# A change to a kernel

A Trainium2 kernel in raw Bass. Each change is traced through the code before it is run; then its result is given, and at the end why.

## The inputs

From the reference program:

~~~python
D_MODEL = 1024
BATCH = 1
SEQ = 256
DEPTH = 1
N_MEM = 256
EPS = 1e-6
GLA_HEADS = 4
GLA_DK = D_MODEL // 16
GLA_DV = D_MODEL // 8
GLA_RANK = 16
GLA_GATE_NORMALIZER = 16.0
GLA_CHUNK = 64
MOBA_HEADS = 4
MOBA_DH = D_MODEL // 16
MOBA_BLOCK = 256
MOBA_TOPK = 3
MOBA_QBLOCK = 128
MEM_HEADS = 4
MEM_DH = D_MODEL // 16
GLA_QK_W = GLA_HEADS * GLA_DK
GLA_V_W = GLA_HEADS * GLA_DV
MOBA_W = MOBA_HEADS * MOBA_DH
MEM_W = MEM_HEADS * MEM_DH
D_MIX = GLA_V_W + MOBA_W + MEM_W
IN_SPLITS = (GLA_QK_W, GLA_QK_W, GLA_V_W, GLA_V_W, GLA_RANK, MOBA_W, MOBA_W, MOBA_W, MEM_W)
D_IN = sum(IN_SPLITS)
N_GROUPS = 4
EXPERTS_PER_GROUP = 8
N_EXPERTS = N_GROUPS * EXPERTS_PER_GROUP
MOE_TOPK = 2
MOE_FF = D_MODEL // 2
MOE_BLOCK = 128
DEPTH_2 = 2
N_MIXERS = 2
N_ATTN_LAYERS = (DEPTH_2 + 1) // 2
N_SSM_LAYERS = DEPTH_2 // 2
HEAD_DIM = 64
N_HEADS = D_MODEL // (2 * HEAD_DIM)
Q_BLOCK = 128
REL_BUCKETS = 32
REL_MAX_DIST = 128
GROUP_CH = 16
GROUPS = D_MODEL // GROUP_CH
SSM_STATE = 64
def setup_inputs(seed=0):
    out = dict(first_inputs(seed))
    for name, value in second_inputs(seed + 1).items():
        if name != "x":
            out[name + "_2"] = value
    return out
def setup_inputs(seed=0):
    import zlib
    import numpy as np
    out = dict(_drawn_inputs(seed))
    spreads = {}
    factors = {'mem_norm_g': 8.0,
     'gla_out_norm_g': 22.44,
     'moba_q_norm_g': 31.181,
     'moba_k_norm_g': 27.407,
     'mem_q_norm_g': 8.0,
     'mem_k_norm_g': 8.0,
     'b_router_group': 51.615,
     'b_router_expert': 24.718,
     'ssm_lam_re_2': 200.0,
     'ssm_c_re_2': 123.528,
     'ssm_c_im_2': 124.536,
     'ssm_b_glu_2': 64.0,
     'b_gla_gk': 3.259,
     'ffn_norm_g': 7.601,
     'attn_subln_g_2': 43.768,
     'ssm_lam_im_2': 33.328,
     'ssm_log_dt_2': 37.248,
     'ssm_b_re_2': 45.736,
     'ssm_b_im_2': 45.584,
     'norm_g_2': 8.0,
     'attn_lam_2': 8.0,
     'rel_bias_2': 5.897,
     'ple_w_gate_2': 3.753}
    for name, (base, spread) in spreads.items():
        noise = np.random.default_rng([zlib.crc32(name.encode()), seed]).standard_normal(out[name].shape)
        drawn = base * np.exp(spread * noise) if base else spread * noise
        out[name] = jnp.asarray(drawn.astype(out[name].dtype))
    for name, factor in factors.items():
        out[name] = (out[name] * factor).astype(out[name].dtype)
    return out
~~~

## The kernel

This version passes the check below. Parts that the changes do not touch are left out, as marked.

~~~python
import math
from collections import namedtuple
from contextlib import ExitStack
import numpy as np
import concourse.bass as bass
from concourse import mybir
F32 = mybir.dt.float32
U32 = mybir.dt.uint32
I32 = mybir.dt.int32
F32R = mybir.dt.float32r
ALU = mybir.AluOpType
ACT = mybir.ActivationFunctionType
AX = mybir.AxisListType
T = 256
# ... lines 15 to 17 left out
SCR = 23500
# ... lines 19 to 47 left out
    def up(self):
        self.n += 1
        return 1
class Order:
    def __init__(self):
        self.place = {}
    def then(self, *names):
        for name in names:
            assert name not in self.place, name
            self.place[name] = len(self.place)
    def __call__(self, *name):
        return self.place[name if len(name) > 1 else name[0]]
class Scr:
    def __init__(self, t, size, at=0):
        self.t, self.size, self.at = t, size, at
    def get(self, *shape):
        n = int(np.prod(shape))
        ap = self.t[:, self.at:self.at + n]
        self.at += n
        assert self.at <= self.size, self.at
        if len(shape) == 2:
            ap = ap.rearrange("p (a b) -> p a b", a=shape[0])
        elif len(shape) == 3:
# ... lines 71 to 83 stand in the diff
).split()
Sems = namedtuple("Sems", SIGNALS)
MUL, ADD, SUB, MAX, MIN = ALU.mult, ALU.add, ALU.subtract, ALU.max, ALU.min
# ... lines 87 to 91 left out
def program(nc, A, out):
    with ExitStack() as ctx:
        def sb(name, shape, dt=F32):
            return ctx.enter_context(nc.sbuf_tensor(name, shape, dt))
# ... lines 96 to 98 left out
        xT = sb("xT", [128, 8, T])
        hT = sb("hT", [128, 8, T])
        sq = sb("sq", [128, 8, T])
        small = sb("small", [128, NSC])
        cst = sb("cst", [128, NCC])
        rstd = sb("rstd", [128, 2, 2 * T])
        flag = sb("flag", [1, 1], I32)
        acc = ctx.enter_context(nc.psum_tensor("acc", [128, 4, 512], F32))
        wkt = [ctx.enter_context(nc.psum_tensor(f"wk{i}", [128, 512], F32)) for i in range(4)]
        acc3 = acc[:, :, :].rearrange("p b (h t) -> p (b h) t", t=T)
        def area(n, *tensors):
            with ExitStack() as c:
                return [c.enter_context(nc.sbuf_tensor(f"{name}{n}", shape, dt)) for name, shape, dt in tensors]
# ... lines 112 to 114 left out
        def cs(name, a=0, b=None):
            x, y = CCOL[name]
            return cst[:, x + a:(y if b is None else x + b)]
        def ng(i, g):
            return sm("norm_g", (i * 8 + g) * 8, (i * 8 + g + 1) * 8)
        def bc(ap, n):
            return ap.rearrange("p (o t) -> p o t", o=1).broadcast_to([128, n, ap.shape[-1]])
        def acc_tile(k):
            return acc[:, k // 2, (k % 2) * T:(k % 2 + 1) * T]
        def pair(b):
            return b[:, :].rearrange("p (a t) -> p a t", a=2)
        def by_k(w, n=8):
            return w.rearrange("p (k n) -> p k n", k=n)
# ... lines 128 to 133 left out
        V, C, G = Own(s.vec), Own(s.scl), Own(s.gps)
        K = Order()
        norms = Order()
# ... lines 137 to 145 stand in the diff
            n = len(units)
            units[name] = (n, src, ncols)
            gone[n] = after if isinstance(after, list) else [after]
        def tile(name):
            n, _, ncols = units[name]
            return ring[:, n % NSLOT, 0:ncols]
# ... lines 152 to 154 left out
        def bank_in(e, k):
            if k >= 4:
                e.wait_ge(freed[k % 4], k // 4)
            return wkt[k % 4]
        def bank_out(e, k):
            e.wait_ge(s.filled, k + 1)
# ... lines 161 to 175 stand in the diff
            e.wait_ge(s.sq, squares(name) + 1)
            b = bank_in(e, k)
            for i, g in enumerate(groups):
                for j in g:
                    m = e.matmul(b[:, i * T:(i + 1) * T], ones, sq[:, j, :], start=j == g[0], stop=j == g[-1])
            m.then_inc(s.filled, 1)
        def root(e, name, n=1):
            k = K("norm", name)
            b = bank_out(e, k)
            e.activation(rstd[:, norms(name) % 2, 0:n * T], b[:, 0:n * T], ACT.Sqrt, bias=cs("eps")).then_inc(freed[k % 4], 1)
        def inverse(e, name, n=1):
            bank_read(e, K("norm", name))
            row = rstd[:, norms(name) % 2, 0:n * T]
            e.reciprocal(row, row).then_inc(s.vec, V.up())
            e.wait_ge(s.vec, V.n)
            return [row[:, i * T:(i + 1) * T] for i in range(n)]
# ... lines 192 to 208 stand in the diff
            b = bank_in(e, k)
            for i in range(8):
                m = e.matmul(b[:, 0:256], lhs[:, i, q * 128:(q + 1) * 128], w[:, i, :], start=i == 0, stop=i == 7)
            m.then_inc(s.filled, 1)
        scr1, = area("_mix", ("scr", [128, SCR], F32))
        S1 = Scr(scr1, SCR)
        mix = S1.get(8, T)
# ... lines 216 to 252 left out
        for x, src, u in (("mbq", "u_in", 6), ("mbk", "u_in", 7)):
# ... lines 254 to 258 left out
        for x, src, u in (("mq", "u_in", 8), ("mk", "u_mem", 0)):
# ... lines 260 to 267 left out
        def attend_pe(e, a):
            for pr in range(2):
                bo = acc[:, pr, 0:T]
                for j in range(2):
# ... lines 272 to 281 left out
                    for kt in range(2):
                        for q in range(2):
                            m = e.transpose(b[:, kt * T + q * 128:kt * T + (q + 1) * 128], Sb[h % 3][:, q, kt * 128:(kt + 1) * 128],
                                            cs("ident"))
# ... lines 286 to 292 stand in the diff
        def attend_dve(e, a, bias):
            for h in range(4):
                S, t = Sb[h % 3], st[h % 3]
                b3 = pair(bank_out(e, K("S", a, h)))
                if bias is None:
                    e.tensor_scalar(S, b3, 0.125, None, MUL).then_inc(freed[K("S", a, h) % 4], 1)
# ... lines 299 to 388 left out
        def mixer_pe(e):
            e.wait_ge(s.ld_cst, 16)
            e.wait_ge(s.ld_small, 16)
            sums(e, "mem", cs("onesD"), [range(8)])
# ... lines 393 to 399 stand in the diff
            m.then_inc(s.filled, 1)
# ... lines 401 to 479 left out
        def mixer_dve(e):
            e.wait_ge(s.ld_cst, 16)
            e.wait_ge(s.ld_small, 16)
            e.memset(qz, 0.0).then_inc(s.vec, V.up())
            e.memset(ATm, 0.0).then_inc(s.vec, V.up())
# ... lines 485 to 491 stand in the diff
                m = e.tensor_scalar(cum[:, j, :], b[:, j * T:(j + 1) * T], sm("b_gk", j, j + 1), 0.0, ADD, MIN)
            m.then_inc(s.gl_in, 1)
            e.wait_ge(s.gl, 1)
            e.tensor_tensor(gl, cum, gl, SUB).then_inc(s.vec, V.up())
# ... lines 496 to 556 left out
            for q in range(2):
                b = bank_out(e, K("mv", q))
                for h in range(4):
                    o = 64 * (h % 2)
# ... lines 561 to 568 stand in the diff
        scr2, WS, Xp, MH, gtail, shift = area(
# ... lines 570 to 572 left out
        L = S2.get(2, 36)
# ... lines 574 to 586 left out
        gm, goh, gex, gsum = R[:, :, 0:1], R[:, :, 1:5], R[:, :, 5:9], R[:, :, 9:10]
# ... lines 588 to 594 stand in the diff
# ... lines 595 to 648 left out
        def down_pe(e, u):
# ... lines 650 to 652 left out
            for t in range(2):
# ... lines 654 to 656 left out
                for hf in range(2):
                    for z in range(2):
                        m = e.matmul(wkt[2 + hf][:, :], MH[:, u % 2, t, :], w[:, z, hf * 512:(hf + 1) * 512],
# ... lines 660 to 668 stand in the diff
                for k in range(8):
                    m = e.matmul(b[:, q * 36:(q + 1) * 36], hT[:, k, q * 128:(q + 1) * 128], wr[:, k, :], start=k == 0, stop=k == 7)
            m.then_inc(s.filled, 1)
# ... lines 672 to 788 left out
        def y_tail(e, x, hf):
# ... lines 790 to 793 left out
            e.activation(ysm[x // 2 % 2][hi, hf * 512:(hf + 1) * 512], wkt[2 + hf][lo, :], ACT.Copy).then_inc(s.m_yl, 1)
        def y_add(e, x, hf):
            hi, _ = side(2 * x)
            y = ysm[x // 2 % 2][hi, hf * 512:(hf + 1) * 512]
# ... lines 798 to 805 stand in the diff
# ... lines 806 to 968 left out
        def late_sp(e):
            e.wait_ge(s.flag, 1)
            v = e.value_load(flag[0:1, 0:1])
            with e.If(v != 0):
# ... lines 973 to 979 stand in the diff
                    e.dma_start(b_tile(n), A["u_moe"][n]).then_inc(b_landed[(n + branch_at) % NSLOT], 16)
                e.wait_ge(s.b_end, 1)
        def late_pe(e):
# ... lines 983 to 991 left out
# ... lines 992 to 998 stand in the diff
# ... lines 999 to 1018 left out
        def late_act(e):
            e.wait_ge(s.flag, 1)
            v = e.value_load(flag[0:1, 0:1])
            with e.If(v != 0):
                for f in range(NU):
# ... lines 1024 to 1027 left out
                    if f % 4 == 0:
# ... lines 1029 to 1032 left out
                        e.activation(cb[x % 2], b[:, 0:T], ACT.Copy).then_inc(b_freed[row_use(x) % 4], 1)
                e.wait_ge(s.b_end, 1)
        def late_dve(e):
# ... lines 1036 to 1042 stand in the diff
                    x = f // 4
                    if f % 4 == 0:
                        if x >= 2:
                            e.wait_ge(s.b_filled, row_use(x - 2) + 1)
                        e.tensor_copy(GT_[x % 2][0:32, 0:128], cs("ident", x, x + 1)[0:32, :].broadcast_to([32, 128])).then_inc(s.b_pick, 1)
# ... lines 1048 to 1057 left out
                e.wait_ge(s.b_dn, NU)
# ... lines 1059 to 1066 stand in the diff
            norms.then(("ffn", c))
# ... lines 1068 to 1071 left out
            K.then(("norm", ("ffn_out", c)))
# ... lines 1073 to 1103 stand in the diff
                e.activation(DN[:, f % 3, 0, :], w[:, 2048:3072], ACT.Copy).then_inc(s.f_dh, 1)
            else:
# ... lines 1106 to 1134 stand in the diff
                e.wait_ge(s.f_g, n + 1)
# ... lines 1136 to 1138 left out
                    e.wait_ge(s.f_dn, c * (NF - 1) + f - 1)
# ... lines 1140 to 1150 stand in the diff
                e.wait_ge(s.f_dl, n + 1)
# ... lines 1152 to 1158 left out
            k_ = K("norm", ("ffn", c))
            bsq = bank_in(e, k_)
            for f in range(NF):
# ... lines 1162 to 1164 left out
                for k in range(8):
                    if f == 0:
                        e.wait_ge(s.f_xs, 8 * c + k + 1)
                        m = e.matmul(bsq[:, 0:T], cs("onesD"), sq[:, k, :], start=k == 0, stop=k == 7)
                        if k == 7:
                            m.then_inc(s.filled, 1)
# ... lines 1171 to 1193 stand in the diff
                if f == 0:
                    row, = inverse(e, ("ffn", c))
# ... lines 1196 to 1202 left out
                e.tensor_tensor(U_, b[:, T:2 * T], row, MUL).then_inc(freed[k % 4], 1)
# ... lines 1204 to 1206 left out
                e.wait_ge(s.f_hh, n + 1)
# ... lines 1208 to 1279 stand in the diff
        o2 = S3.get(8, T)
# ... lines 1281 to 1285 left out
        lm = [S3.get(2), S3.get(2)]
# ... lines 1287 to 1293 stand in the diff
                load(("qk", u), A["u_qkv"][u], 2048, (s.filled, K("qk", u) + 1))
# ... lines 1295 to 1302 left out
            for c in range(4):
                load(("o", c), A["u_o"][c], 2048, (s.o2, c + 1))
# ... lines 1305 to 1313 stand in the diff
            e.wait_ge(s.lamt, 1)
# ... lines 1315 to 1326 left out
            for h in range(8):
# ... lines 1328 to 1350 left out
                e.activation(o2[:, h, :], b[:, 0:T], ACT.Copy).then_inc(freed[k % 4], 1)
            for p in range(4):
                bank_read(e, K("O2", 2 * p + 1))
                square(e, ("o2", p), o2[:, 2 * p:2 * p + 2, :], 2)
# ... lines 1355 to 1371 stand in the diff
                    token_major(e, K("V", c, q), by_k(tile(("V", c))), hT, q)
# ... lines 1373 to 1403 left out
            for c in range(4):
                arrived(e, ("o", c))
                w = by_k(tile(("o", c)))
                for k in range(8):
                    for d in range(2 * c, 2 * c + 2):
# ... lines 1409 to 1418 stand in the diff
            lv = sm("lamv").rearrange("p (a b n) -> p a b n", a=2, b=2)
            e.tensor_tensor(lamt, lv[:, :, 0, :], lv[:, :, 1, :], MUL).then_inc(s.vec, V.up())
            e.wait_ge(s.vec, V.n)
            e.tensor_reduce(lam[:, 0:2], lamt, AX.X, ADD).then_inc(s.lamt, 1)
# ... lines 1423 to 1452 left out
            e.tensor_scalar(g, g, 1.0 - (0.8 - 0.6), None, MUL).then_inc(s.vec, V.up())
            e.wait_ge(s.vec, V.n)
            for p in range(4):
                rows = inverse(e, ("o2", p), 2)
# ... lines 1457 to 1467 stand in the diff
        Cre, Cim, Cx, Cy = (S4.get(32, 32) for _ in range(4))
        th, nn, tmpa = ([S4.get(T) for _ in range(2)] for _ in range(3))
        tab = [S4.get(2, T) for _ in range(3)]
        pr, pq, ww = ([S4.get(2, T) for _ in range(2)] for _ in range(3))
        md = [S4.get(4, T) for _ in range(3)]
        zz = S4.get(8, T)
# ... lines 1474 to 1487 stand in the diff
            e.activation(tmp, f, ACT.Abs).then_inc(s.scl, C.up())
            e.activation(s_out, f, ACT.Sin, scale=TWO_PI * (1 - 1e-7))
            e.wait_ge(s.scl, C.n)
            e.activation(c_out, tmp, ACT.Sin, scale=-TWO_PI, bias=cs("halfpi")).then_inc(done, 1)
        def tables_act(e, i):
            if i >= 3:
                e.wait_ge(s.W, i - 2)
# ... lines 1495 to 1504 stand in the diff
            e.activation(r_, tB, ACT.Exp).then_inc(s.rx, 1)
            e.wait_ge(s.fr, 1)
# ... lines 1507 to 1511 left out
            for u in range(4):
# ... lines 1513 to 1515 left out
                    bank_read(e, K("val", u - 1))
# ... lines 1517 to 1525 stand in the diff
            for a, Bt in enumerate((Bre, Bim)):
# ... lines 1527 to 1536 stand in the diff
            e.wait_ge(s.ssB, 1)
            for i in range(NS):
# ... lines 1539 to 1542 left out
                dst = acc[rr, k // 2, (k % 2) * T:(k % 2 + 1) * T]
# ... lines 1544 to 1547 left out
            for u in range(4):
                arrived(e, ("gate", u))
# ... lines 1550 to 1556 stand in the diff
                e.wait_ge(s.vec, V.n)
            def tables(i):
                ph, th_, nn_ = phi[:, i:i + 1], th[i % 2], nn[i % 2]
                own(e.tensor_scalar(nn_, cs("tvec"), ph, MAGIC, MUL, ADD))
                own(e.tensor_scalar(nn_, nn_, MAGIC, None, SUB))
# ... lines 1562 to 1569 stand in the diff
            e.wait_ge(s.rx, 1)
# ... lines 1571 to 1628 left out
            for u in range(4):
# ... lines 1630 to 1632 left out
                for j in range(2):
                    c = 2 * u + j
# ... lines 1635 to 1647 stand in the diff
# ... lines 1648 to 1686 left out
        def _(e):
# ... lines 1688 to 1695 left out
# ... lines 1696 to 1704 stand in the diff
# ... lines 1705 to 1715 left out
        def _(e):
# ... lines 1717 to 1727 left out
    K, N = w.shape
    return np.ascontiguousarray(w.reshape(K // 128, 128, N).transpose(1, 0, 2).reshape(128, -1))
def _glu_units(wg, wu, wd):
    n, _, F = wg.shape
# ... lines 1732 to 1739 left out
    gu = np.stack([w.reshape(n, 8, 128, 2, 256).transpose(0, 3, 2, 1, 4) for w in (wg, wu)], 4)
    gu = gu.reshape(2 * n, 128, 4096)
    dn = wd.reshape(n, 2, 2, 128, 1024).transpose(0, 1, 3, 2, 4).reshape(2 * n, 128, 2048)
# ... lines 1743 to 1804 left out
    a["u_ple"] = np.stack([c([_ktile(f["ple_w_gate_2"][i][:, h:h + 256]),
                              _ktile(f["ple_w_proj_2"][i][:, h:h + 256])], 1)
                           for i in range(2) for h in range(0, 1024, 256)])
# ... lines 1808 to 1837 left out
        src = f[k][0].reshape(8, 4, 2, 64, 16).transpose(0, 1, 2, 4, 3)
# ... lines 1839 to 1843 left out
        src = f[k][0].reshape(32, 2, 16, 64).transpose(0, 1, 3, 2)
# ... lines 1845 to 1849 left out
def kernel(**inputs):
# ... lines 1851 to 1856 left out
    arrays, A = {}, {}
    for name, a in lay.items():
        arrays[f"in_{name}"] = a
        A[name] = nc.dram_tensor(f"in_{name}", a.shape, _mybir.dt.from_np(a.dtype), kind="ExternalInput").ap()
    for name in ("sBre", "sBim"):
        A[name] = A[name].rearrange("p (a b) -> p a b", a=8)
    for name in ("sCre", "sCim"):
        A[name] = A[name].rearrange("p (a b) -> p a b", a=32)
    A["mbias"] = A["mbias"].rearrange("p (a b) -> p a b", a=4)
    A["rscratch"] = nc.dram_tensor("rscratch", (16, 512), F32, kind="Internal").ap()
# ... lines 1867 to 1871 left out
~~~

## The check

Each version is built for the chip and then run in the instruction-level simulator with its race detector on. The run must end, and the outputs must be finite and agree with the reference within bounds. A version can fail by a data race, a semaphore race, a deadlock, NaN or inf, wrong values, a read of memory that it has not written, or a refusal by the build. The simulator fills memory that was never written with NaN and refuses most reads of bytes that still belong to an earlier tile.

## Change 1, to the kernel above

~~~diff
--- before.py
+++ after.py
@@ -71,13 +71,13 @@
             ap = ap.rearrange("p (a b c) -> p a b c", a=shape[0], b=shape[1])
         return ap
 SIGNALS = (
-    "ld_x ld_cst ld_small ld_mem ld_mb ld_p ld_ssm fin x_out vec scl gps fence "
-    "filled acc_full acc_free sq sqk h x_new "
+    "ld_x ld_cst ld_small ld_mem ld_mb ld_p ld_ssm fin vec scl gps left_pe left_act left_dve left_pool "
+    "filled acc_full acc_free sq sqk gk h x_new "
     "E gl_in gl cum expN glc expE mixed vz S P attn "
     "logits gex gexd e2 e2d M flag late h2 sel m_hi m_lo m_used m_gl m_fold m_sil m_act m_tr m_mh m_mhl "
     "m_yl m_y m_gat m_xh m_xl m_gt m_G m_comb m_shift "
     "f_gh f_gl f_dh f_dl f_xh f_xl f_xs f_g f_s f_p f_hh f_hl f_dn f_as "
-    "sig ple "
+    "ple_y "
     "rvec rv lamt lame zq q2 kf V S2 P2 o2 o2n "
     "dtx tB rx fr sn ssB tab th md W drive y_ gelu "
     "b_filled b_cT b_pick b_row b_sil b_hid b_dn b_end"
@@ -137,9 +137,18 @@
         squares = Order()
         fulls = Order()
         fulls.then("gla", ("att", 0, 0), ("att", 0, 1), ("att", 1, 0), ("att", 1, 1), *[("ffn", c) for c in range(4)])
-        accs = Order()
-        accs.then("gla", ("att", 0, 0), ("att", 0, 1), ("att", 1, 0), ("att", 1, 1), "mix", "moe", ("ffn", 0), "o",
-                  ("ffn", 1), ("ple", 0), ("ffn", 2), "ssm", ("ffn", 3), ("ple", 1))
+        x_at = Order()
+        x_at.then("mix", ("ffn", 0), "o", ("ffn", 1), ("ple", 0), ("ffn", 2), "ssm", ("ffn", 3), ("ple", 1))
+        sq_at = Order()
+        sq_at.then("ffn", ("ffn_out", 0), "qkv", "o_out", ("ffn_out", 1), ("ple", 0), ("ple_out", 0), ("ffn_out", 2), "ssm", "z",
+                   ("ffn_out", 3), ("ple", 1), ("ple_out", 1))
+        g_at = Order()
+        g_at.then(("ffn_out", 0), "o_out", ("ffn_out", 1), ("ple_out", 0), ("ffn_out", 2), "z", ("ffn_out", 3), ("ple_out", 1))
+        gave = {"moe": (s.x_new, 4), ("ffn", 0): (s.acc_free, 6)}
+        for n, name in enumerate((("att", 0, 0), ("att", 0, 1), ("att", 1, 0), ("att", 1, 1), "mix")):
+            gave[name] = (s.acc_free, n + 1)
+        for n, name in enumerate(("o", ("ffn", 1), ("ple", 0), ("ffn", 2), "ssm", ("ffn", 3), ("ple", 1))):
+            gave[name] = (s.gk, 4 * n + 4)
         units = {}
         gone = {}
         def load(name, src, ncols, after):
@@ -161,15 +170,22 @@
             return wkt[k % 4]
         def bank_read(e, k):
             e.wait_ge(freed[k % 4], k // 4 + 1)
-        def acc_in(e, *name):
-            if accs(*name):
-                e.wait_ge(s.acc_free, accs(*name))
+        def acc_in(e, name):
+            if name in gave:
+                e.wait_ge(*gave[name])
         def acc_out(e, *name):
             e.wait_ge(s.acc_full, fulls(*name) + 1)
+        def leave(e):
+            e.drain().then_inc({nc.tensor: s.left_pe, nc.scalar: s.left_act, nc.vector: s.left_dve, nc.gpsimd: s.left_pool}[e], 1)
+        def enter(e, n):
+            for x in (s.left_pe, s.left_act, s.left_dve, s.left_pool):
+                e.wait_ge(x, n)
         def fence(e, n):
-            e.drain().then_inc(s.fence, 1)
-            e.wait_ge(s.fence, 4 * n)
+            leave(e)
+            enter(e, n)
         def square(e, name, src, n=8):
+            if squares(name):
+                e.wait_ge(s.filled, K("norm", list(squares.place)[squares(name) - 1]) + 1)
             e.activation(sq[:, 0:n, :], src, ACT.Square).then_inc(s.sq, 1)
         def sums(e, name, ones, groups):
             k = K("norm", name)
@@ -192,17 +208,57 @@
         def scaled(e, name, dst, src, g):
             row, = inverse(e, name)
             for k in range(8):
-                m = e.scalar_tensor_tensor(out=dst[:, k, :], in0=src[:, k, :], scalar=g[:, k:k + 1], in1=row, op0=MUL, op1=MUL)
-            m.then_inc(s.h, 1)
+                e.scalar_tensor_tensor(out=dst[:, k, :], in0=src[:, k, :], scalar=g[:, k:k + 1], in1=row, op0=MUL, op1=MUL).then_inc(s.h, 1)
+        def h_tile(e, name, k=7):
+            e.wait_ge(s.h, 8 * h_at[name] + k + 1)
+        def x_pair(e, name, j):
+            e.wait_ge(s.x_new, 4 * x_at(name) + j + 1)
+        def squares_act(e, name, after):
+            for j in range(4):
+                x_pair(e, after, j)
+                e.activation(sq[:, 2 * j:2 * j + 2, :], xT[:, 2 * j:2 * j + 2, :], ACT.Square).then_inc(s.sqk, 1)
+        def sums_pe(e, name):
+            k = K("norm", name)
+            b = bank_in(e, k)
+            for j in range(4):
+                e.wait_ge(s.sqk, 4 * sq_at(name) + j + 1)
+                for i in range(2 * j, 2 * j + 2):
+                    m = e.matmul(b[:, 0:T], cs("onesD"), sq[:, i, :], start=i == 0, stop=i == 7)
+            m.then_inc(s.filled, 1)
+        def add_act(e, name, src, g, ready):
+            for j in range(4):
+                ready(j)
+                e.activation(sq[:, 2 * j:2 * j + 2, :], src[:, 2 * j:2 * j + 2, :], ACT.Square).then_inc(s.sqk, 1)
+            for k in range(8):
+                m = e.activation(hT[:, k, :], src[:, k, :], ACT.Copy, scale=g[:, k:k + 1])
+                if k % 2:
+                    m.then_inc(s.gk, 1)
+            root(e, name)
+        def add_dve(e, name, share=1.0):
+            row, = inverse(e, name)
+            def plus(j):
+                e.wait_ge(s.vec, done[j])
+                e.tensor_tensor(xT[:, 2 * j:2 * j + 2, :], xT[:, 2 * j:2 * j + 2, :], sq[:, 2 * j:2 * j + 2, :], ADD).then_inc(s.x_new, 1)
+            done = []
+            for j in range(4):
+                e.wait_ge(s.gk, 4 * g_at(name) + j + 1)
+                e.scalar_tensor_tensor(out=sq[:, 2 * j:2 * j + 2, :], in0=hT[:, 2 * j:2 * j + 2, :], scalar=share, in1=bc(row, 2),
+                                       op0=MUL, op1=MUL).then_inc(s.vec, V.up())
+                done.append(V.n)
+                if j:
+                    plus(j - 1)
+            plus(3)
         for name in ("mem", "attn"):
             squares.then(name)
             norms.then(name)
             K.then(("norm", name))
-        h_at = {"mem": 1, "attn": 2, "ffn": 3, "qkv": 4, ("ple", 0): 5, "ssm": 6, ("ple", 1): 7}
-        def feature_major(e, k, w, rhs, n=2):
+        h_at = {"mem": 0, "attn": 1, "ffn": 2, "qkv": 3, ("ple", 0): 4, "ssm": 5, ("ple", 1): 6}
+        def feature_major(e, k, w, rhs, n=2, new=None):
             b = bank_in(e, k)
             for j in range(n):
                 for i in range(8):
+                    if new and j == 0:
+                        h_tile(e, new, i)
                     m = e.matmul(b[:, j * T:(j + 1) * T], w[:, i, j * 128:(j + 1) * 128], rhs[:, i, :], start=i == 0, stop=i == 7)
             m.then_inc(s.filled, 1)
         def token_major(e, k, w, lhs, q):
@@ -286,7 +342,7 @@
                     m.then_inc(s.filled, 1)
                     bank_read(e, k)
                     if j == 0:
-                        acc_in(e, "att", a, pr)
+                        acc_in(e, ("att", a, pr))
                     for kt in range(2):
                         m = e.matmul(bo, vz[:, kt, h, :], pT[h % 2][:, kt, :], start=j == 0 and kt == 0, stop=j == 1 and kt == 1)
                     m.then_inc(s.attn, 1) if j == 0 else m.then_inc(s.acc_full, 1)
@@ -393,7 +449,7 @@
             sums(e, "attn", cs("onesD"), [range(8)])
             arrived(e, "q")
             w0 = by_k(tile("q"))
-            e.wait_ge(s.h, h_at["attn"])
+            h_tile(e, "attn")
             b = bank_in(e, K("lr"))
             for k in range(8):
                 m = e.matmul(b[0:16, 0:T], w0[:, k, 256:272], hT[:, k, :], start=k == 0, stop=k == 7)
@@ -485,7 +541,7 @@
             e.wait_ge(s.ld_mem, 16)
             scaled(e, "mem", mh, hT, sm("mem_g"))
             e.wait_ge(s.ld_x, 16)
-            e.wait_ge(s.h, h_at["mem"])
+            h_tile(e, "mem")
             scaled(e, "attn", hT, xT, sm("attn_g"))
             b = bank_out(e, K("gk"))
             for j in range(2):
@@ -561,8 +617,9 @@
                     m = e.tensor_copy(vz[:, q, h, o:o + 64], b[:, h * 64:h * 64 + 64])
                 m.then_inc(freed[K("mv", q) % 4], 1)
             attend_dve(e, 1, None)
-            e.wait_ge(s.mixed, 4)
-            e.tensor_tensor(xT[:, :, :], xT[:, :, :], acc3, ADD).then_inc(s.acc_free, 1)
+            for c in range(4):
+                e.wait_ge(s.mixed, c + 1)
+                e.tensor_tensor(xT[:, 2 * c:2 * c + 2, :], xT[:, 2 * c:2 * c + 2, :], acc3[:, 2 * c:2 * c + 2, :], ADD).then_inc(s.x_new, 1)
         def mixer_pool(e):
             fence(e, 1)
         S2SIZE = 4900
@@ -588,7 +645,6 @@
         les, m1, oh1, les2 = R[:, :, 10:18], R[:, :, 18:19], R[:, :, 19:27], R[:, :, 27:35]
         m2, oh2, e2, p1, p2 = R[:, :, 35:36], R[:, :, 36:44], R[:, :, 44:45], R[:, :, 45:46], R[:, :, 46:47]
         c8, both, mtop = R[:, :, 48:56], R[:, :, 64:72], R[:, :, 95:96]
-        squares.then("ffn")
         norms.then("ffn")
         K.then(("norm", "ffn"), "logits", "rank", *[("h2", q, hf) for q in range(2) for hf in range(2)])
         before_moe = [sum(1 for k in K.place.values() if k % 4 == i) for i in range(4)]
@@ -660,9 +716,9 @@
                                      start=u % 2 == 0 and t == 0 and z == 0, stop=u % 2 == 1 and t == 1 and z == 1, skip_group_check=True)
                 m.then_inc(s.m_used, 1)
         def moe_pe(e):
-            fence(e, 2)
-            sums(e, "ffn", cs("onesD"), [range(8)])
-            e.wait_ge(s.h, h_at["ffn"])
+            leave(e)
+            sums_pe(e, "ffn")
+            h_tile(e, "ffn")
             wr = by_k(sm("w_r"))
             b = bank_in(e, K("logits"))
             for q in range(2):
@@ -798,8 +854,9 @@
             e.wait_ge(s.m_yl, 2 * x + hf + 1)
             e.tensor_tensor(y, wkt[2 + hf][hi, :], y, ADD).then_inc(s.m_y, 1)
         def moe_act(e):
-            fence(e, 2)
-            square(e, "ffn", xT[:, :, :])
+            leave(e)
+            squares_act(e, "ffn", "mix")
+            enter(e, 2)
             split_hi(e, *parts[0:4])
             root(e, "ffn")
             e.activation(shift[64:128, :], cs("ident", 64, 128)[64:128, :], ACT.Copy).then_inc(s.m_shift, 1)
@@ -973,7 +1030,7 @@
                 for n in range(branch_at - NSLOT, branch_at):
                     for w in gone[n]:
                         e.wait_ge(*w)
-                e.wait_ge(s.acc_free, accs("moe") + 1)
+                e.wait_ge(*gave["ffn", 0])
                 for n in range(2 * NH + 1):
                     if n >= NSLOT:
                         e.wait_ge(s.b_filled, use_of(2 * ((n - NSLOT) // 2) + 1) + 1)
@@ -992,7 +1049,7 @@
             e.wait_ge(s.flag, 1)
             v = e.value_load(flag[0:1, 0:1])
             with e.If(v != 0):
-                e.wait_ge(s.acc_free, accs("moe") + 1)
+                e.wait_ge(*gave["ffn", 0])
                 b = b_in(e, 0)
                 for q in range(2):
                     m = e.transpose(b[0:32, q * 128:(q + 1) * 128], late[:, q, :], cs("ident"))
@@ -1036,7 +1093,7 @@
             e.wait_ge(s.flag, 1)
             v = e.value_load(flag[0:1, 0:1])
             with e.If(v != 0):
-                e.wait_ge(s.acc_free, accs("moe") + 1)
+                e.wait_ge(*gave["ffn", 0])
                 b = b_out(e, 0)
                 e.tensor_copy(combT[0:32, :], b[0:32, 0:T]).then_inc(b_freed[0], 1)
                 for f in range(NU):
@@ -1059,8 +1116,12 @@
                 e.tensor_tensor(xT[:, :, :], xT[:, :, :], acc3, ADD).then_inc(s.b_end, 1)
                 e.wait_ge(s.b_end, 1)
         NF = FF_TILES
-        ffn_area = [area(f"_ffn{c}", ("gu", [128, 2, 2, 2048], F32R), ("dn", [128, 3, 2, 1024], F32R),
-                         ("hx", [128, 2, 8, T], F32R), ("hh", [128, 2, 2, T], F32R)) for c in range(4)]
+        GU0 = sb("gu0", [128, 2, 2048], F32R)
+        HX = sb("hx", [128, 2, 8, T], F32R)
+        ffn_area = [area(f"_ffn{c}", ("gu", [128, 2, 2048], F32R), ("dn", [128, 3, 2, 1024], F32R), ("hh", [128, 2, 2, T], F32R))
+                    for c in range(4)]
+        def gu_of(c, f):
+            return ffn_area[c][0] if f % 2 else GU0
         rest_order = [("ffn", 0), "attn", ("ffn", 1), ("ple", 0), ("ffn", 2), "ssm", ("ffn", 3), ("ple", 1)]
         fence_of = {x: 3 + n for n, x in enumerate(rest_order)}
         def plan_ffn(c):
@@ -1073,31 +1134,10 @@
         def ffn_g(c):
             a = ((c // 2) * 8 + 4 * (c % 2)) * 8
             return sm("norm_g", a, a + 8), sm("norm_g", a + 8, a + 16)
-        x_at = {("ffn", 0): 8, "o": 16, ("ffn", 1): 24, ("ffn", 2): 32, ("ffn", 3): 40}
-        def norm_add_act(e, name):
-            for k in range(8):
-                e.activation(sq[:, k, :], acc3[:, k, :], ACT.Square).then_inc(s.sqk, 1)
-            root(e, name)
-        def norm_add_pe(e, name, base):
-            k_ = K("norm", name)
-            b = bank_in(e, k_)
-            for k in range(8):
-                e.wait_ge(s.sqk, base + k + 1)
-                m = e.matmul(b[:, 0:T], cs("onesD"), sq[:, k, :], start=k == 0, stop=k == 7)
-            m.then_inc(s.filled, 1)
-        def norm_add_dve(e, name, g, use, half=False):
-            if half:
-                e.tensor_scalar(g, g, 0.5, None, MUL).then_inc(s.vec, V.up())
-                e.wait_ge(s.vec, V.n)
-            row, = inverse(e, name)
-            for k in range(8):
-                e.scalar_tensor_tensor(out=sq[:, k, :], in0=acc3[:, k, :], scalar=g[:, k:k + 1], in1=row, op0=MUL, op1=MUL
-                                       ).then_inc(s.vec if k < 7 else s.acc_free, V.up() if k < 7 else 1)
-                e.wait_ge(*((s.vec, V.n) if k < 7 else (s.acc_free, accs(*use) + 1)))
-                e.tensor_tensor(xT[:, k, :], xT[:, k, :], sq[:, k, :], ADD).then_inc(s.x_new, 1)
+        before_ffn = {1: "o", 2: ("ple", 0), 3: "ssm"}
         def ffn_split_hi(e, c, f, dn):
             w = tile(("ffn", c, f))
-            GU, DN, _, _ = ffn_area[c]
+            _, DN, _ = ffn_area[c]
             if dn:
                 if f >= 3:
                     e.wait_ge(s.f_dn, c * (NF - 1) + f - 2)
@@ -1106,29 +1146,38 @@
                 arrived(e, ("ffn", c, f))
                 if f >= 2:
                     e.wait_ge(s.filled, K("u", c, f - 2) + 1)
-                e.activation(GU[:, f % 2, 0, :], w[:, 0:2048], ACT.Copy).then_inc(s.f_gh, 1)
+                e.activation(gu_of(c, f)[:, 0, :], w[:, 0:2048], ACT.Copy).then_inc(s.f_gh, 1)
         def ffn_split_lo(e, c, f, dn):
             w = tile(("ffn", c, f))
-            GU, DN, _, _ = ffn_area[c]
+            _, DN, _ = ffn_area[c]
             if dn:
                 e.wait_ge(s.f_dh, c * NF + f + 1)
                 e.tensor_tensor(DN[:, f % 3, 1, :], w[:, 2048:3072], DN[:, f % 3, 0, :].bitcast(F32), SUB).then_inc(s.f_dl, 1)
             else:
                 e.wait_ge(s.f_gh, c * NF + f + 1)
-                e.tensor_tensor(GU[:, f % 2, 1, :], w[:, 0:2048], GU[:, f % 2, 0, :].bitcast(F32), SUB).then_inc(s.f_gl, 1)
+                e.tensor_tensor(gu_of(c, f)[:, 1, :], w[:, 0:2048], gu_of(c, f)[:, 0, :].bitcast(F32), SUB).then_inc(s.f_gl, 1)
+        def ffn_early_act(e, c):
+            ffn_split_hi(e, c, 0, False)
+        def ffn_early_dve(e, c):
+            ffn_split_lo(e, c, 0, False)
         def ffn_act(e, c):
-            fence(e, fence_of["ffn", c])
-            _, _, HX, HH = ffn_area[c]
-            g, _ = ffn_g(c)
-            ffn_split_hi(e, c, 0, False)
-            ffn_split_hi(e, c, 0, True)
+            leave(e)
+            if c == 0:
+                enter(e, fence_of["ffn", 0])
+                ffn_early_act(e, 0)
+            _, _, HH = ffn_area[c]
+            g, g_out = ffn_g(c)
             for k in range(8):
+                if c and k % 2 == 0:
+                    x_pair(e, before_ffn[c], k // 2)
                 e.activation(HX[:, 0, k, :], xT[:, k, :], ACT.Copy, scale=g[:, k:k + 1]).then_inc(s.f_xh, 1)
                 e.activation(sq[:, k, :], xT[:, k, :], ACT.Square).then_inc(s.f_xs, 1)
+            enter(e, fence_of["ffn", c])
             for f in range(NF):
                 n = c * NF + f
                 if f == 0:
                     root(e, ("ffn", c))
+                    ffn_split_hi(e, c, 0, True)
                 if f + 1 < NF:
                     ffn_split_hi(e, c, f + 1, False)
                 G_, U_, S_ = (hT[:, 3 * (f % 2) + i, :] for i in range(3))
@@ -1140,11 +1189,10 @@
                 e.activation(HH[:, f % 2, 0, :], U_, ACT.Copy).then_inc(s.f_hh, 1)
                 if f + 1 < NF:
                     ffn_split_hi(e, c, f + 1, True)
-            acc_out(e, ("ffn", c))
-            norm_add_act(e, ("ffn_out", c))
+            add_act(e, ("ffn_out", c), acc3, g_out, lambda j: acc_out(e, "ffn", c))
         def ffn_pe(e, c):
-            fence(e, fence_of["ffn", c])
-            GU, DN, HX, HH = ffn_area[c]
+            leave(e)
+            _, DN, HH = ffn_area[c]
             def down(f):
                 n = c * NF + f
                 e.wait_ge(s.f_hl, n + 1)
@@ -1171,23 +1219,26 @@
                         e.wait_ge(s.f_xl, 8 * c + k + 1)
                     for a in range(2):
                         for i, (x, y) in enumerate(THREE):
-                            m = e.matmul(b[:, a * T:(a + 1) * T], GU[:, f % 2, x, a * 1024 + k * 128:a * 1024 + (k + 1) * 128],
+                            m = e.matmul(b[:, a * T:(a + 1) * T], gu_of(c, f)[:, x, a * 1024 + k * 128:a * 1024 + (k + 1) * 128],
                                          HX[:, y, k, :], start=k == 0 and a == 0 and i == 0, stop=k == 7 and i == 2, skip_group_check=True)
                 m.then_inc(s.filled, 1)
                 if f:
                     down(f - 1)
             down(NF - 1)
-            norm_add_pe(e, ("ffn_out", c), x_at["ffn", c] - 8)
+            sums_pe(e, ("ffn_out", c))
         def ffn_dve(e, c):
-            fence(e, fence_of["ffn", c])
-            _, _, HX, HH = ffn_area[c]
-            g, g_out = ffn_g(c)
-            ffn_split_lo(e, c, 0, False)
-            ffn_split_lo(e, c, 0, True)
+            leave(e)
+            if c == 0:
+                enter(e, fence_of["ffn", 0])
+                ffn_early_dve(e, 0)
+            _, DN, HH = ffn_area[c]
+            g, _ = ffn_g(c)
             for k in range(8):
                 e.wait_ge(s.f_xh, 8 * c + k + 1)
                 e.scalar_tensor_tensor(out=HX[:, 1, k, :], in0=xT[:, k, :], scalar=g[:, k:k + 1], in1=HX[:, 0, k, :].bitcast(F32),
                                        op0=MUL, op1=SUB).then_inc(s.f_xl, 1)
+            enter(e, fence_of["ffn", c])
+            ffn_split_lo(e, c, 0, True)
             for f in range(NF):
                 n = c * NF + f
                 k = K("u", c, f)
@@ -1208,72 +1259,66 @@
                 e.tensor_tensor(HH[:, f % 2, 1, :], U_, HH[:, f % 2, 0, :].bitcast(F32), SUB).then_inc(s.f_hl, 1)
                 if f + 1 < NF:
                     ffn_split_lo(e, c, f + 1, True)
-            norm_add_dve(e, ("ffn_out", c), g_out, (("ffn", c),), half=True)
+            add_dve(e, ("ffn_out", c), 0.5)
         def ffn_pool(e, c):
-            fence(e, fence_of["ffn", c])
+            leave(e)
         def ple_area(i):
-            scr, = area(f"_ple{i}", ("scr", [128, SCR], F32))
-            S = Scr(scr, SCR, 1536)
+            scr, = area(f"_ple{i}", ("scr", [128, 2560], F32))
+            S = Scr(scr, 2560)
             return S.get(2, T), S.get(8, T)
         ple_tiles = [ple_area(i) for i in range(2)]
         def plan_ple(i):
-            squares.then(("ple", i))
             norms.then(("ple", i))
             K.then(("norm", ("ple", i)), *[("g", i, c) for c in range(4)])
             for c in range(4):
-                load(("ple", i, c), A["u_ple"][4 * i + c], 2560, (s.ple, 4 * i + c + 1))
-            squares.then(("ple_out", i))
+                load(("ple", i, c), A["u_ple"][4 * i + c], 2560, (s.filled, K("g", i, c) + 1))
             norms.then(("ple_out", i))
             K.then(("norm", ("ple_out", i)))
         def ple_act(e, i):
-            fence(e, fence_of["ple", i])
+            leave(e)
+            squares_act(e, ("ple", i), ("ffn", 2 * i + 1))
+            root(e, ("ple", i))
             pTt, sg = ple_tiles[i]
+            enter(e, fence_of["ple", i])
             e.dma_start(pTt, A["pT"][i].rearrange("(k p) t -> p k t", p=128)).then_inc(s.ld_p, 16)
-            square(e, ("ple", i), xT[:, :, :])
-            root(e, ("ple", i))
             for c in range(4):
                 k = K("g", i, c)
                 b = bank_out(e, k)
                 e.activation(sg[:, 2 * c:2 * c + 2, :], pair(b), ACT.Sigmoid).then_inc(freed[k % 4], 1)
-            e.wait_ge(s.acc_free, accs("ple", i) + 1)
-            square(e, ("ple_out", i), sg)
-            root(e, ("ple_out", i))
+            if i == 0:
+                ffn_early_act(e, 2)
+            add_act(e, ("ple_out", i), sg, ng(i, 7), lambda j: e.wait_ge(s.ple_y, 4 * i + j + 1))
         def ple_pe(e, i):
-            fence(e, fence_of["ple", i])
+            leave(e)
             pTt, sg = ple_tiles[i]
-            sums(e, ("ple", i), cs("onesD"), [range(8)])
-            e.wait_ge(s.h, h_at["ple", i])
+            sums_pe(e, ("ple", i))
             e.wait_ge(s.ld_p, 16 * (i + 1))
-            acc_in(e, "ple", i)
+            acc_in(e, ("ple", i))
             for c in range(4):
                 arrived(e, ("ple", i, c))
                 w = tile(("ple", i, c))
-                feature_major(e, K("g", i, c), by_k(w[:, 0:2048]), hT)
                 wp = by_k(w[:, 2048:2560], 2)
                 for k in range(2):
                     for d in range(2 * c, 2 * c + 2):
-                        m = e.matmul(acc_tile(d), wp[:, k, (d % 2) * 128:(d % 2 + 1) * 128], pTt[:, k, :], start=k == 0 and d % 2 == 0,
-                                     stop=k == 1, skip_group_check=True)
-                m.then_inc(s.ple, 1)
-            sums(e, ("ple_out", i), cs("onesD"), [range(8)])
+                        e.matmul(acc_tile(d), wp[:, k, (d % 2) * 128:(d % 2 + 1) * 128], pTt[:, k, :], start=k == 0 and d % 2 == 0,
+                                 stop=k == 1, skip_group_check=True)
+                feature_major(e, K("g", i, c), by_k(w[:, 0:2048]), hT, new=("ple", i) if c == 0 else None)
+            sums_pe(e, ("ple_out", i))
         def ple_dve(e, i):
-            fence(e, fence_of["ple", i])
+            leave(e)
             pTt, sg = ple_tiles[i]
             scaled(e, ("ple", i), hT, xT, ng(i, 6))
-            e.wait_ge(s.ple, 4 * i + 4)
-            bank_read(e, K("g", i, 3))
-            e.tensor_tensor(sg, sg, acc3, MUL).then_inc(s.acc_free, 1)
-            row, = inverse(e, ("ple_out", i))
-            g = ng(i, 7)
-            for k in range(8):
-                m = e.scalar_tensor_tensor(out=hT[:, k, :], in0=sg[:, k, :], scalar=g[:, k:k + 1], in1=row, op0=MUL, op1=MUL)
-            m.then_inc(s.vec, V.up())
-            e.wait_ge(s.vec, V.n)
-            e.tensor_tensor(xT[:, :, :], xT[:, :, :], hT[:, :, :], ADD).then_inc(s.x_out, 1)
+            for c in range(4):
+                y = sg[:, 2 * c:2 * c + 2, :]
+                bank_read(e, K("g", i, c))
+                e.tensor_tensor(y, y, acc3[:, 2 * c:2 * c + 2, :], MUL).then_inc(s.ple_y, 1)
+                if c == 2 and i == 0:
+                    ffn_early_dve(e, 2)
+            add_dve(e, ("ple_out", i))
         def ple_pool(e, i):
-            fence(e, fence_of["ple", i])
-        scr3, = area("_att", ("scr", [128, SCR], F32))
-        S3 = Scr(scr3, SCR, 1536)
+            leave(e)
+        scr3, = area("_att", ("scr", [128, 16000], F32))
+        S3 = Scr(scr3, 16000)
         qz2 = S3.get(16, T)
         kf = S3.get(8, T)
         Vt = S3.get(2, 1024)
@@ -1287,7 +1332,6 @@
         rvec = S3.get(512)
         lamt = S3.get(2, 64)
         def plan_attn():
-            squares.then("qkv")
             norms.then("qkv")
             K.then(("norm", "qkv"), "rel", *[("qk", u) for u in range(8)], *[("V", c, q) for c in range(4) for q in range(2)])
             for u in range(8):
@@ -1305,9 +1349,10 @@
             norms.then("o_out")
             K.then(("norm", "o_out"))
         def attn_act(e):
-            fence(e, fence_of["attn"])
-            square(e, "qkv", xT[:, :, :])
+            leave(e)
+            squares_act(e, "qkv", ("ffn", 0))
             root(e, "qkv")
+            enter(e, fence_of["attn"])
             bank_read(e, K("rel"))
             rdram = A["rscratch"]
             e.dma_start(rdram, rvec[0:16, :]).then_inc(s.rv, 16)
@@ -1355,17 +1400,16 @@
                 if p >= 2:
                     e.wait_ge(s.o2n, p - 1)
                 root(e, ("o2", p), 2)
-            e.wait_ge(s.o2, 4)
-            norm_add_act(e, "o_out")
+            ffn_early_act(e, 1)
+            add_act(e, "o_out", acc3, ng(0, 3), lambda j: e.wait_ge(s.o2, j + 1))
         def attn_pe(e):
-            fence(e, fence_of["attn"])
-            sums(e, "qkv", cs("onesD"), [range(8)])
+            leave(e)
+            sums_pe(e, "qkv")
             b = bank_in(e, K("rel"))
             e.matmul(b[0:16, :], sm("relb")[0:32, :], cs("bucket")[0:32, :], start=True, stop=True).then_inc(s.filled, 1)
-            e.wait_ge(s.h, h_at["qkv"])
             for u in range(8):
                 arrived(e, ("qk", u))
-                feature_major(e, K("qk", u), by_k(tile(("qk", u))), hT)
+                feature_major(e, K("qk", u), by_k(tile(("qk", u))), hT, new="qkv" if u == 0 else None)
             for c in range(4):
                 arrived(e, ("V", c))
                 for q in range(2):
@@ -1409,10 +1453,11 @@
                         m = e.matmul(acc_tile(d), w[:, k, (d % 2) * 128:(d % 2 + 1) * 128], o2[:, k, :], start=k == 0 and d % 2 == 0,
                                      stop=k == 7, skip_group_check=True)
                 m.then_inc(s.o2, 1)
-            norm_add_pe(e, "o_out", x_at["o"] - 8)
+            sums_pe(e, "o_out")
         def attn_dve(e):
-            fence(e, fence_of["attn"])
+            leave(e)
             scaled(e, "qkv", hT, xT, ng(0, 2))
+            enter(e, fence_of["attn"])
             k = K("rel")
             b = bank_out(e, k)
             e.tensor_tensor(rvec[0:16, :], b[0:16, :], cs("cut")[0:16, :], ADD).then_inc(freed[k % 4], 1)
@@ -1457,11 +1502,12 @@
                 for j in range(2):
                     m = e.scalar_tensor_tensor(out=o2[:, 2 * p + j, :], in0=o2[:, 2 * p + j, :], scalar=g, in1=rows[j], op0=MUL, op1=MUL)
                 m.then_inc(s.o2n, 1)
-            norm_add_dve(e, "o_out", ng(0, 3), ("o",))
+            ffn_early_dve(e, 1)
+            add_dve(e, "o_out")
         def attn_pool(e):
-            fence(e, fence_of["attn"])
-        scr4, = area("_ssm", ("scr", [128, SCR], F32))
-        S4 = Scr(scr4, SCR, 1536)
+            leave(e)
+        scr4, = area("_ssm", ("scr", [128, 18400], F32))
+        S4 = Scr(scr4, 18400)
         r_, phi, wre, wim = (S4.get(32) for _ in range(4))
         tA, tB, tC, tE = (S4.get(32) for _ in range(4))
         Bre, Bim = S4.get(8, 128), S4.get(8, 128)
@@ -1474,14 +1520,12 @@
         zs = S4.get(2, T)
         NS = 32
         def plan_ssm():
-            squares.then("ssm")
             norms.then("ssm")
             K.then(("norm", "ssm"), *[("drive", i) for i in range(NS)])
             for u in range(4):
                 K.then(("gate", u), ("val", u))
                 load(("gate", u), A["u_glu"][2 * u], 2048, (s.filled, K("gate", u) + 1))
                 load(("val", u), A["u_glu"][2 * u + 1], 2048, (s.filled, K("val", u) + 1))
-            squares.then("z")
             norms.then("z")
             K.then(("norm", "z"))
         def sincos_act(e, s_out, c_out, f, tmp, done):
@@ -1495,10 +1539,12 @@
             e.wait_ge(s.th, i + 1)
             sincos_act(e, tab[i % 3][:, 1, :], tab[i % 3][:, 0, :], th[i % 2], tmpa[i % 2], s.tab)
         def ssm_act(e):
-            fence(e, fence_of["ssm"])
+            leave(e)
+            squares_act(e, "ssm", ("ffn", 2))
+            root(e, "ssm")
+            enter(e, fence_of["ssm"])
             for x, n in ((Bre, "sBre"), (Bim, "sBim"), (Cx, "sCre"), (Cy, "sCim")):
                 e.dma_start(x, A[n]).then_inc(s.ld_ssm, 16)
-            square(e, "ssm", xT[:, :, :])
             root(e, "ssm")
             e.activation(tA, sm("log_dt"), ACT.Exp).then_inc(s.dtx, 1)
             e.wait_ge(s.tB, 1)
@@ -1517,9 +1563,8 @@
                 for j in range(2):
                     m = e.activation(zs[:, j, :], b[:, j * T:(j + 1) * T], ACT.Sigmoid, bias=sm("b_glu", 8 + 2 * u + j, 9 + 2 * u + j))
                 m.then_inc(freed[k % 4], 1)
-            bank_read(e, K("val", 3))
-            square(e, "z", zz)
-            root(e, "z")
+            ffn_early_act(e, 3)
+            add_act(e, "z", zz, ng(1, 3), lambda j: bank_read(e, K("val", j)))
         def drive_pe(e, i):
             k, rr = i // 4, slice(32 * (i % 4), 32 * (i % 4) + 32)
             b = bank_in(e, K("drive", i))
@@ -1527,10 +1572,10 @@
                 m = e.matmul(b[:, a * T:(a + 1) * T], Bt[rr, k, :], hT[rr, k, :], start=True, stop=True)
             m.then_inc(s.filled, 1)
         def ssm_pe(e):
-            fence(e, fence_of["ssm"])
-            sums(e, "ssm", cs("onesD"), [range(8)])
+            leave(e)
+            sums_pe(e, "ssm")
             e.wait_ge(s.ld_ssm, 64)
-            e.wait_ge(s.h, h_at["ssm"])
+            h_tile(e, "ssm")
             drive_pe(e, 0)
             drive_pe(e, 1)
             acc_in(e, "ssm")
@@ -1550,7 +1595,7 @@
                 feature_major(e, K("gate", u), by_k(tile(("gate", u))), hT)
                 arrived(e, ("val", u))
                 feature_major(e, K("val", u), by_k(tile(("val", u))), hT)
-            sums(e, "z", cs("onesD"), [range(8)])
+            sums_pe(e, "z")
         def ssm_dve(e):
             def own(m):
                 m.then_inc(s.vec, V.up())
@@ -1562,8 +1607,9 @@
                 if i >= 2:
                     e.wait_ge(s.tab, i - 1)
                 e.scalar_tensor_tensor(out=th_, in0=cs("tvec"), scalar=ph, in1=nn_, op0=MUL, op1=SUB).then_inc(s.th, 1)
-            fence(e, fence_of["ssm"])
+            leave(e)
             scaled(e, "ssm", hT, xT, ng(1, 2))
+            enter(e, fence_of["ssm"])
             e.wait_ge(s.dtx, 1)
             own(e.tensor_tensor(tB, sm("lam_re"), tA, MUL))
             e.tensor_tensor(tC, sm("lam_im"), tA, MUL).then_inc(s.tB, 1)
@@ -1635,13 +1681,8 @@
                     m = e.scalar_tensor_tensor(out=zz[:, c, :], in0=b[:, j * T:(j + 1) * T], scalar=sm("b_glu", c, c + 1), in1=zs[:, j, :],
                                                op0=ADD, op1=MUL)
                 m.then_inc(freed[k % 4], 1)
-            row, = inverse(e, "z")
-            g = ng(1, 3)
-            for k in range(8):
-                m = e.scalar_tensor_tensor(out=hT[:, k, :], in0=zz[:, k, :], scalar=g[:, k:k + 1], in1=row, op0=MUL, op1=MUL)
-            m.then_inc(s.vec, V.up())
-            e.wait_ge(s.vec, V.n)
-            e.tensor_tensor(xT[:, :, :], xT[:, :, :], hT[:, :, :], ADD).then_inc(s.acc_free, 1)
+            ffn_early_dve(e, 3)
+            add_dve(e, "z")
         def ssm_pool(e):
             fence(e, fence_of["ssm"])
             for i in range(NS):
@@ -1696,9 +1737,10 @@
             ssm_act(e)
             ffn_act(e, 3)
             ple_act(e, 1)
-            e.wait_ge(s.x_out, 2)
-            e.dma_start(out.rearrange("(k p) t -> p k t", p=128), xT[:, :, :]).then_inc(s.fin, 16)
-            e.wait_ge(s.fin, 16)
+            for j in range(4):
+                x_pair(e, ("ple", 1), j)
+                e.dma_start(out.rearrange("(k p) t -> p k t", p=128)[:, 2 * j:2 * j + 2, :], xT[:, 2 * j:2 * j + 2, :]).then_inc(s.fin, 16)
+            e.wait_ge(s.fin, 64)
         @block.vector
         def _(e):
             mixer_dve(e)
~~~

### Trace

1. The diff, in order.
- SIGNALS: fence, x_out, sig and ple go; left_pe/act/dve/pool, gk and ple_y come.
- `accs` becomes x_at, sq_at, g_at and `gave`. `acc_in` takes one name.
- `fence` splits into `leave` and `enter`. `square` gains a wait on filled.
- `scaled` increments h per tile. New helpers: h_tile, x_pair, squares_act, sums_pe, add_act, add_dve.
- Mixer: the add to xT goes by pairs with x_new. MoE: squares by pairs; late waits go through `gave`.
- FFN: GU0 and HX become permanent, gu of odd f stays in the area, and the early splits come in.
- PLE, attention and SSM: areas shrink, `leave` goes first and `enter` later, the tail becomes add_act/add_dve.
- Output: four DMAs, fin 64.

2. acc_free counts. The first five releases (gla and four att) give 1..5. `gave` asks 1..4 for att and 5 for "mix". The mix add now increments x_new, so "moe" waits (x_new, 4). The moe release is then the sixth, and ffn 0 waits (acc_free, 6). The release lines for gla, att and moe are left out; the constants agree with the old places less one after mix.

3. gk counts. g_at gives ffn_out0 0, o_out 1, ffn_out1 2, ple_out0 3, ffn_out2 4, z 5, ffn_out3 6. `gave` gives o 4, ffn1 8, ple0 12, ffn2 16, ssm 20, ffn3 24, ple1 28. Each is the end of the preceding add_act, whose copies of acc (or of sg/zz, themselves made after acc was read) are then complete. The counts match.

4. sqk and x_new. sq_at has thirteen names, in the order of the calls: ffn, ffn_out0, qkv, o_out, and so on to ple_out1. Each call increments four times and sums_pe waits 4·place+j+1. For x_new, mix gives 1..4, ffn0 5..8 and o 9..12. Ple1 at place 8 gives 33..36, which the output loop awaits. These agree.

5. Is sq overwritten while it is being read? add_dve writes sq only after `inverse`, which needs root, which needs filled from the PE sums. `plus(j)` waits `s.vec, done[j]` and increments x_new after reading sq pair j. squares_act waits x_pair(j) before it rewrites that pair. For o2, `square` waits the previous norm's filled. Nothing is left open here.

6. Does the early start touch memory of a foreign area? GU0 and HX are their own tensors. ffn_early_act(1) runs after `enter(attn)`, (2) after `enter(ple 0)`, (3) after `enter(ssm)`. ffn_early_dve waits f_gh, so it inherits that order. DN is written after `enter` on both engines. In ple, pTt and sg are written after ACT's enter; the DVE touches sg only after bank_read of a sigmoid release. The bytes stay apart.

7. hT in add_act. The copies to hT follow all four `ready` calls: acc_full for FFN (the down matmuls needed f_hl, after the DVE's use of U_), o2 for attention, ple_y for PLE, val reads for SSM. The PE readers of hT are complete by then. ACT may scale by a per-partition SBUF operand, so the operand is legal.

8. FFN order for c≥1. ACT: HX and sq by x_pair, enter, root. PE's f=0 matmuls need f_gl (early), f_xl and f_xs; the DVE gives f_xl before its enter. Root waits for filled from that PE loop, and none of its inputs needs ACT's DN split, which follows. No cycle appears.

9. SSM act. The lines now read:
`leave(e)`, `squares_act(e, "ssm", ("ffn", 2))`, `root(e, "ssm")`, `enter(e, fence_of["ssm"])`, four dma_start, and then the unchanged context line `root(e, "ssm")`, then tA. In PLE the old root was deleted, and in attention there is only one. Here two calls stand.

10. What does the second call do? root computes k = K("norm","ssm"). bank_out waits filled ≥ k+1, long met. It reads wkt[k%4][:, 0:256], writes `rstd[:, norms("ssm") % 2, 0:T]`, and increments freed[k%4] again.

11. Who else uses that rstd row? DVE: `leave(e)`, then `scaled(e, "ssm", hT, xT, ng(1, 2))`. Its inverse waits freed[k%4] ≥ k//4+1, met by the first root. It then runs `e.reciprocal(row, row)` in place, and eight scalar_tensor_tensor read row.

12. Does `enter` between the two roots order them? It waits left_dve ≥ fence_of["ssm"] = 8. The DVE makes that increment in leave, before scaled. So enter is met without the reciprocal having run. The four DMA starts wait on nothing. The second Sqrt write to row is therefore unordered with the DVE's reciprocal and its eight reads, in both directions: a write against a read and write on the same SBUF bytes. If it lands after the reciprocal, row holds the root instead of its inverse.

13. The bank next. The key k+4 is ("drive", 3), since K places drive 0..31 right after the norm. Its bank_in waits freed[k%4] ≥ (k+4)//4 = k//4+1, met by the first root alone. That wait alone does not keep PE from writing the bank while the second root reads it. The PE does wait h_tile first, but that comes from the DVE, not from ACT's second root; its wait for ssB, which the DVE raises after waiting for ACT's dtx, does put drive 3 behind that root.

14. The semaphore. The extra increment takes freed[k%4] one ahead. ("drive", 7), key k+8, waits k//4+2, which the second root alone can meet. This is a consequence later in time than step 12.

15. Could the doubled root hang? All its waits are already met and the extra counts only make waits pass sooner. No hang follows.

16. Output tail. x_pair("ple",1) gates each DMA and fin reaches 4·16 = 64. It closes. It comes after the SSM in any case.

17. Weighing. The unordered write of rstd against the DVE reciprocal exists on every schedule and is met first, as SSM starts. The freed count that runs one ahead and wrong values come behind it. Stages before the SSM show no fault in the printed lines. The forecast is a data race on rstd between ACT's second root and the DVE's inverse/scaled.

Verdict before the run: it fails with a data race (chance of passing: 4 in 100).

### Result

The version failed with a data race.

~~~text
RaceCondition: Single-core race (core 0)
WRITE(rstd) without proper synchronization with prior op WRITE(rstd) which is DVE instruction #1431, but this WRITE is only synchronized with DVE instructions through #1430.
Prior Instruction I-25952 : DVE Reciprocal wait:S[freed0]>=48 out=[dt.float32@rstd_set+512:[[1024, 128], [1, 256]]] in=[dt.float32@rstd_set+512:[[1024, 128], [1, 256]]]  update:S[vec]++1
Current Instruction I-21742 : ACT Activation wait:S[filled]>=189 out=[dt.float32@rstd_set+512:[[1024, 128], [1, 256]]] in=[dt.float32@wk0_set:[[512, 128], [1, 256]], dt.float32@cst_set+776:[[2571, 128], [1, 1]], 1, 0] func=ActivationFunctionType.Sqrt  update:S[freed0]++1
~~~

## Trying a fix

Step 12 found it: the message's ACT Sqrt (filled >= 189, freed0 update) is the second `root(e, "ssm")`, unordered with DVE Reciprocal #1431 on rstd. Removing that leftover call also cures step 14; the early call must stay. No other printed root is doubled.

~~~diff
--- before.py
+++ after.py
@@ -1546,5 +1546,4 @@
             for x, n in ((Bre, "sBre"), (Bim, "sBim"), (Cx, "sCre"), (Cy, "sCim")):
                 e.dma_start(x, A[n]).then_inc(s.ld_ssm, 16)
-            root(e, "ssm")
             e.activation(tA, sm("log_dt"), ACT.Exp).then_inc(s.dtx, 1)
             e.wait_ge(s.tB, 1)
~~~

One root now writes the rstd row before `inverse` and increments freed once, so the row is ordered and drive 7's count is right again. No later wait needs the removed increment, since each key expects one release. The remaining risk is a second fault in the SSM tail, ffn 3, ple 1 or the four output DMAs, which the run had not all reached; their printed counts for gk, sqk, x_new and h agree. Chance of passing: 85 in 100.

The patched version passed the check.

The run confirms the repair in the simulator; the patched version was not run on a chip. For the order alone either call could have gone, since `inverse` waits for the release of the one that is left; the early call has to stay only to keep what the change set out to do. Nothing of the change is given up, since the early root stays ahead of `enter`. That each drive key is released once rests on lines left out. The printed lines show no other place to mend.

## Why change 1 failed

The deciding rule is the simulator's race rule, as the message applies it: a write must be synchronized with the prior write to the same bytes, and synchronization through the DVE instruction before that one does not count.

Before the change `ssm_act` had one `root(e, "ssm")`, after its fence, and `inverse` waited for that call's freed increment. That wait protected the row.

A chip would be exposed too: the Trainium skill's big-picture page says engines run in parallel, ordered only by semaphores, and calls unsynced access to the same memory a real hazard. A Sqrt that lands after the reciprocal and before the last of the eight reads would leave the root where its inverse is needed (not run).

The trace in hindsight. The forecast was right. Steps 9 to 12 decided it, and their numbers recount correctly.

Step 5 is loose: "For o2, `square` waits the previous norm's filled". `squares.then("qkv")` is deleted, so the first o2 square likely waits on "mk"; the o2 registration is left out. The qkv root's own filled wait covers that case.

Step 2 rests on left-out release lines. Steps 13 and 14 recount at k = 188: ("drive", 3) waits 48, ("drive", 7) waits 49, and the second root also raises freed0 to 49. Nothing of this was reported, and the patched version has no second root. Its pass settles the doubts of steps 2 to 8 in the simulator only.

To carry over. When a call is moved ahead of a fence, check that its old copy is gone; if both remain, check whether some wait orders the second write against the consumer's work, and whether the extra semaphore count can meet a later wait too soon. A fence increment that the consumer makes before its work does not order that work; here the DVE made it before `scaled` in the old code too, and what moved was its wait, `enter`.
